# A change to a kernel

A Trainium2 kernel in Tile. Each change is traced through the code before it is run; then its result is given, and at the end why.

## The inputs

From the reference program:

~~~python
D_MODEL = 1024
BATCH = 1
SEQ = 512
DEPTH = 2
N_META = 16
MIX_WIDTH = D_MODEL
FOX_WIDTH = MIX_WIDTH // 2
RET_WIDTH = MIX_WIDTH - FOX_WIDTH
FOX_HEAD_DIM = 64
FOX_HEADS = FOX_WIDTH // FOX_HEAD_DIM
RET_HEADS = 4
RET_HEAD_DIM = RET_WIDTH // RET_HEADS
D_FF = -(-8 * D_MODEL // (3 * 256)) * 256
BLOCK_Q = 128
RET_CHUNK = 128
ROPE_BASE = 10000.0
EPS = 1e-6
FGATE_BIAS_MEAN = 3.0
RET_LOG_GAMMA = tuple(math.log(1.0 - 2.0 ** (-5 - h)) for h in range(RET_HEADS))
IN_SIZES = (FOX_WIDTH, FOX_WIDTH, FOX_WIDTH, FOX_HEADS, RET_WIDTH, RET_WIDTH, RET_WIDTH, RET_WIDTH)
IN_COLS = sum(IN_SIZES)
SPLIT_POINTS = tuple(int(v) for v in np.cumsum(IN_SIZES)[:-1])
kernel_name = "hymba_fox_retnet_hybrid"
_drawn_inputs = setup_inputs
def setup_inputs(seed: int = 0) -> dict:
    key = jax.random.key(seed)
    ks = jax.random.split(key, 12)
    f32 = jnp.float32
    x = jax.random.normal(ks[0], (BATCH, SEQ, D_MODEL), f32)
    meta_tokens = jax.random.normal(ks[1], (N_META, D_MODEL), f32)
    attn_norm = 1.0 + 0.02 * jax.random.normal(ks[2], (DEPTH, D_MODEL), f32)
    w_in = jax.random.normal(ks[3], (DEPTH, D_MODEL, IN_COLS), f32) * D_MODEL ** -0.5
    b_fgate = FGATE_BIAS_MEAN + 0.5 * jax.random.normal(ks[4], (DEPTH, FOX_HEADS), f32)
    ret_gn = 1.0 + 0.02 * jax.random.normal(ks[5], (DEPTH, RET_WIDTH), f32)
    w_out = jax.random.normal(ks[6], (DEPTH, MIX_WIDTH, D_MODEL), f32) * MIX_WIDTH ** -0.5
    ffn_norm = 1.0 + 0.02 * jax.random.normal(ks[7], (DEPTH, D_MODEL), f32)
    w_gate = jax.random.normal(ks[8], (DEPTH, D_MODEL, D_FF), f32) * D_MODEL ** -0.5
    w_up = jax.random.normal(ks[9], (DEPTH, D_MODEL, D_FF), f32) * D_MODEL ** -0.5
    w_down = jax.random.normal(ks[10], (DEPTH, D_FF, D_MODEL), f32) * D_FF ** -0.5
    final_norm = 1.0 + 0.02 * jax.random.normal(ks[11], (D_MODEL,), f32)
    return {"x": x, "meta_tokens": meta_tokens, "attn_norm": attn_norm, "w_in": w_in,
            "b_fgate": b_fgate, "ret_gn": ret_gn, "w_out": w_out, "ffn_norm": ffn_norm,
            "w_gate": w_gate, "w_up": w_up, "w_down": w_down, "final_norm": final_norm}
def setup_inputs(seed=0):
    import zlib
    import numpy as np
    out = dict(_drawn_inputs(seed))
    spreads = {}
    factors = {'ret_gn': 4.224, 'ffn_norm': 2.727, 'final_norm': 2.824}
    for name, (base, spread) in spreads.items():
        noise = np.random.default_rng([zlib.crc32(name.encode()), seed]).standard_normal(out[name].shape)
        drawn = base * np.exp(spread * noise) if base else spread * noise
        out[name] = __import__('jax').numpy.asarray(drawn.astype(out[name].dtype))
    for name, factor in factors.items():
        out[name] = (out[name] * factor).astype(out[name].dtype)
    return out
~~~

## The kernel

This version passes the check below. Parts that the changes do not touch are left out, as marked.

~~~python
import math
from contextlib import ExitStack
import numpy as np
import concourse.bass as bass
import concourse.tile as tile
from concourse import mybir
from concourse._compat import with_exitstack
F32 = mybir.dt.float32
F32R = mybir.dt.float32r
AF = mybir.ActivationFunctionType
ALU = mybir.AluOpType
D = 1024
NK = D // 128
SEQ = 512
META = 16
T = SEQ + META
DEPTH = 2
FH = 8
FP = FH // 2
RH = 4
DFF = 2816
NF = DFF // 128
ROUNDS = ((0, 2), (2, 6), (6, 10), (10, 14), (14, 18), (18, 22))
PLAIN = 2
SEVENTHS = (1, 2, 3, 4)
SEVEN = (0, 1, 2, 3)
HB = NK // 2
EPS = 1e-6
NBLK = SEQ // 128
TP = 128 * (NBLK + 1)
GAMMA = tuple(1.0 - 2.0 ** (-5 - h) for h in range(RH))
NEG = -1.0e30
HALF = T // 2
PSTEP = 416
UP = 1
LEAD = 14
@with_exitstack
def hybrid_kernel(ctx, tc, x_t, w_in, w_fl, w_out, w_gate, w_up, w_down, vecs, b_fg, rope, decay, mask, ident, out_t):
    nc = tc.nc
    const = ctx.enter_context(tc.tile_pool(name="const", bufs=1))
    state = ctx.enter_context(tc.tile_pool(name="state", bufs=1))
    wp = ctx.enter_context(tc.tile_pool(name="wp", bufs=2))
    tmp = ctx.enter_context(tc.tile_pool(name="tmp", bufs=2))
    h = [state.tile([128, T], F32, name=f"h{k}") for k in range(NK)]
    idt = const.tile([128, 128], F32, name="idt")
    msk = const.tile([128, T], F32, name="msk")
    pick = const.tile([32 + FH, FH], F32, name="pick")
    vec = const.tile([128, vecs.shape[1]], F32, name="vec")
    nc.scalar.dma_start(vec, vecs)
    bfg = const.tile([FH, DEPTH], F32, name="bfg")
    ones = const.tile([128, 128], F32R, name="ones")
    nc.vector.memset(ones.bitcast(F32), 1.0)
    wide = tmp.tile([128, T], F32R, name="wide", tag="sg", bufs=1)[:, 0:512]
    nc.vector.memset(wide.bitcast(F32), 1.0)
    epsc = const.tile([128, 1], F32, name="epsc")
    nc.vector.memset(epsc, EPS)
# ... lines 57 to 63 stand in the diff
        if side in phase:
            old, cm = phase.pop(side)
            cm.__exit__(None, None, None)
            phase.pop(old)
        if name:
            cm = tc.tile_pool(name=name, bufs=1, side=side, reuse_waits="tile")
            phase[side] = name, cm
            phase[name] = cm.__enter__()
    def enter_att(l):
        enter("att")
        enter("fox", "right")
        q_tiles[:] = [phase["fox"].tile([128, T], F32R, name=f"qo{s}") for s in range(2)]
        k_tiles[:] = [phase["fox"].tile([128, T], F32R, name=f"kc{s}") for s in range(2)]
        f_tiles[:] = [phase["fox"].tile([32 + FH, T], F32R, name="fs")]
        for s in range(2):
            rest = slice(64 * (1 - s), 64 * (2 - s))
            zero(l, k_tiles[s][rest].bitcast(F32))
            nc.gpsimd.memset(q_tiles[s][rest].bitcast(F32), 1.0)
        zero(l, f_tiles[0].bitcast(F32))
        p_tiles[:] = [phase["fox"].tile([128, PSTEP * NBLK + 128], F32, name="pr")]
        zero(l, ends(p_tiles[0])[96:128, :, META:2 * META])
        v_tiles[:] = [phase["fox"].tile([128, TP], F32, name=f"pd{i}") for i in range(2)]
        for t in v_tiles:
            zero(l, t[:, T:TP])
        t_tiles[:] = [phase["fox"].tile([128, NBLK + 1, T], F32R, name=f"pt{i}") for i in "hl"]
        for t in t_tiles:
            nc.gpsimd.memset(corners(t).bitcast(F32), 0.0)
        if l == 0:
            nc.gpsimd.memset(t_tiles[0][:, 4, 0:META].bitcast(F32), 0.0)
# ... lines 93 to 98 stand in the diff
    def ends(t):
        return t.rearrange("p (n c) -> p n c", c=2 * META)[:, 4::(PSTEP + 128) // (2 * META)]
    def corners(t):
        return t.rearrange("p j c -> p (j c)").rearrange("p (n c) -> p n c", c=META)[:, ::(T + 128) // META]
    def repeat(vt, c0, n, at):
        nc.scalar.copy(vt[:, at:at + 32 * n].rearrange("p (n c) -> p n c", c=32)[:, :, 0:META],
                       vt[:, c0:c0 + META].unsqueeze(1).broadcast_to([128, n, META]))
    def zero(l, t):
        nc.gpsimd.memset(t, 0.0)
    def take(lst, key):
        t = lst[rot[key] % len(lst)]
        rot[key] += 1
        return t
    def sv(t, real, p0=0, p1=128):
        if real:
            return t[p0:p1, META:T]
        return t[p0:p1, 0:T].rearrange("p (a b) -> p a b", a=2)
    def pv(ps, real, p0=0, p1=128):
        if real:
            return ps[p0:p1, 0, 0:SEQ]
        return ps[p0:p1, :, 0:HALF]
    def pieces(real):
        if real:
            return [(META, T)]
        return [(0, HALF), (HALF, T)]
    def vcol(c):
        return vec[:, c:c + 1]
    def split(hi, lo, src, pinned=False):
        return [pin(f, pinned).ins for f in (nc.scalar.copy(hi, src), nc.vector.tensor_sub(lo, src, hi.bitcast(F32)))]
    jobs = []
    later = set()
    def fetch(j):
        job = jobs[j]
        if "load" in job:
            job["load"]()
        elif "raw" not in job:
            n = job["src"].shape[1]
            job["raw"] = wp.tile([128, NK, 128], F32, name="raw", tag="raw", bufs=4)
            if j > 1:
                nc.sync.dma_start(job["raw"], job["src"]) if n == NK else \
                    nc.sync.dma_start(job["raw"][:, 0:n], job["src"])
    def slot(i):
        pool, n, size = (phase["ring"], f"f{i - 2}", HB) if i > 1 else (wp, f"{i}", NK)
        return [pool.tile([128, size, 128], F32R, name=p + n, tag=p + n, bufs=1) for p in ("whi", "wlo")]
    def wring():
        rot[""] += 1
        return slot((rot[""] - 1) % 2)
    def convert(j, upto=NK, pinned=False):
        if j >= len(jobs):
            return
        job = jobs[j]
        fetch(j)
        if "make" in job:
            if "w" not in job:
                n = job["n"]
                hi, lo = job["home"]() if "home" in job else slot(job["slot"])
                job["w"] = [(NK, hi, lo)]
                job["make"](hi[:, 0:n], lo[:, 0:n])
            return
        n = job["src"].shape[1]
        if "w" not in job:
            job["w"] = job["own"]() if job["own"] else \
                [(NK, *wring())]
            job["split"] = 0
        sub = nc.gpsimd.tensor_sub if job["pool"] else nc.vector.tensor_sub
        while job["split"] < min(n, upto):
            c0 = job["split"]
            c1 = min(n, c0 + (2 if j < 2 and c0 < 4 else 4))
            size, hi, lo = job["w"][c0 // job["w"][0][0]]
            o = c0 % size
            hi, lo = hi[:, o:o + c1 - c0], lo[:, o:o + c1 - c0]
            marks, after, before = job["after"] or (None, None, None)
            with tc.high_priority() if j == 5 else tc.issue_after(marks[after]) if after else ExitStack():
                pin(nc.scalar.copy(hi, job["raw"][:, c0:c1]), pinned)
            step = 1 if job["pool"] else c1 - c0
            with tc.issue_after(marks[before]) if before else ExitStack():
                for c in range(0, c1 - c0, step):
                    pin(sub(lo[:, c:c + step], job["raw"][:, c0 + c:c0 + c + step], hi[:, c:c + step].bitcast(F32)), pinned)
            job["split"] = c1
    def dense_steps(src, parts, pool=False, banks=False, ahead=(1, 4), own=None, wait=None, far=False, after=None):
        j = len(jobs)
        jobs.append({"src": src, "pool": pool, "own": own, "after": after})
        def chunk(k0, k, n, xs, cols, ps, done):
            def go():
                convert(j)
                if k == 0:
                    t = [psum_a() for _ in cols] if banks else psum()
# ... lines 186 to 197 left out
                for half, at_step in enumerate(ahead):
                    if k0 + k == at_step:
                        convert(j + 1, 4 * half + 4)
                        if far:
                            convert(j + 2, 4 * half + 4)
# ... lines 203 to 226 left out
    def banks(ffn):
        for cm in reversed(phase.pop("banks", [])):
# ... lines 229 to 231 left out
        phase["banks"] = cms = [tc.tile_pool(name=n, bufs=k, space=bass.MemoryType.PSUM, reuse_waits="tile") for n, k in (("psd", 2), ("psa", 4))]
        for n, cm in zip(("psd", "psa"), cms):
            phase[n] = cm.__enter__()
        rot.update(psd=0, psa=0, ffn=ffn)
    def bank_tile(key, n, i, shape):
        tag, bufs = key, n
# ... lines 238 to 242 left out
        return phase[key].tile([128, *shape], F32, name=tag, tag=tag, bufs=bufs)
    def psum(i=None):
        return bank_tile("psd", 2, i, (2, 512))
    def psum_a(i=None):
        return bank_tile("psa", 4, i, (512,))
    tags = {"tq": ("w", 4), "xsw": ("w", 4), "sq": ("w", 4), "sd": ("w", 4), "ol": ("w", 4), "z": ("w", 4),
            "z2": ("w", 4), "sqh": ("sqh", 1), "sql": ("sql", 1), "ge": ("nwt", 1), "r": ("w", 4),
            "sg": ("sg", 1), "R": ("R", 1), "nwt": ("nwt", 1), "ss": ("nwt", 1)}
    def tt(name, dt=F32):
        tag, bufs = tags[name]
        return tmp.tile([128, T], dt, name=name, tag=tag, bufs=bufs)
    def at(tag, dt=F32R, shape=(128, T), bufs=None):
        return phase["att"].tile(list(shape), dt, name=tag, tag=tag, bufs=bufs)
    def fft(tag, dt=F32R, shape=(128, T), bufs=None):
        return phase["ffn"].tile(list(shape), dt, name=tag, tag=tag, bufs=bufs)
    def col_parts(src, cols, pinned=False):
        c_all = slice(cols[0][0], cols[-1][1])
        sh = tt("sqh", F32R)
        sl = tt("sql", F32R)
        split(sh[:, c_all], sl[:, c_all], src[:, c_all], pinned)
        return sh, sl
    def first_rounding(st):
        c = slice(0, T)
        sh, sl = st["parts"] = tt("sqh", F32R), tt("sql", F32R)
        st["rounding"] = pin(nc.scalar.copy(sh[:, c], st["acc"][:, c])).ins
        pin(nc.vector.tensor_sub(sl[:, c], st["acc"][:, c], sh[:, c].bitcast(F32)))
    def col_rstd(parts, n, cols, rname, pinned=False, aside=False, mark=None):
        c_all = slice(cols[0][0], cols[-1][1])
        views = [psum_a()[:, 0:c1 - c0] for c0, c1 in cols]
# ... lines 272 to 274 left out
        with tc.high_priority():
            r = tt(rname)
            a = tt("nwt")
            for v, (c0, c1) in zip(views, cols):
                pin(nc.scalar.activation(r[:, c0:c1], v, AF.Ln, bias=epsc, scale=1.0 / n), pinned)
            if aside:
                t = tt("sq")
                for v, (c0, c1) in zip(views, cols):
                    nc.scalar.copy(t[:, c0:c1], v)
# ... lines 284 to 294 left out
    REAL = ((META, T),)
# ... lines 296 to 299 left out
    def scale_split(st, gcol, cols, then=None):
# ... lines 301 to 314 left out
    def squares(st, cols, pinned=False, att=True):
        c = slice(cols[0][0], cols[-1][1])
        acc = tt("ss")
        for k in range(NK):
# ... lines 319 to 322 left out
            else:
                sq = tt("sq")
# ... lines 325 to 327 left out
                with ExitStack() if att else tc.high_priority():
# ... lines 329 to 332 left out
        with ExitStack() if att else tc.high_priority():
            st["parts"] = col_parts(acc, cols)
    def rstd(st, cols, rname="R", pinned=False):
        st["R"] = col_rstd(st["parts"], D, cols, rname, pinned)
    def mix_tile(i):
        return at(f"mxh{i}"), at(f"mxl{i}")
# ... lines 339 to 343 left out
    def gate_weights(l, st, pinned=False):
        st["wf"] = [at(f"mx{p}2", shape=(128, HB, 128)) for p in "hl"]
# ... lines 346 to 348 left out
    def forget_gates(l, st):
# ... lines 350 to 352 left out
        else:
            for t, src in ((bfg, b_fg), (idt, ident), (msk[:, T - 128:T], mask)):
                nc.sync.dma_start(t, src)
            nc.vector.tensor_add(pick, idt[0:32 + FH, 0:FH], idt[0:32 + FH, 32:32 + FH])
        wf = st["wf"]
        psf = [psum_a() for _ in FULL]
# ... lines 359 to 363 left out
        z = tt("z")[0:FH]
        z2 = tt("z2")[0:FH]
        for ps, (c0, c1) in zip(psf, FULL):
            with ExitStack() if l else tc.high_priority():
                with ExitStack() if l else tc.issue_after(st["rounding"]):
                    nc.scalar.copy(z2[:, c0:c1], ps[32:32 + FH, 0:c1 - c0])
                nc.vector.tensor_add(z[:, c0:c1], ps[0:FH, 0:c1 - c0], z2[:, c0:c1])
        st["z"] = z
    def forget_sums(l, st):
        z = st["z"]
        z2 = tt("z2")[0:FH]
        with ExitStack() if l else tc.high_priority():
# ... lines 376 to 381 left out
            nc.scalar.copy(f_tiles[0][0:FH], z2)
            nc.vector.tensor_sub(f_tiles[0][32:32 + FH], z2, f_tiles[0][0:FH].bitcast(F32))
# ... lines 384 to 389 left out
    def transpose_into(src, offs):
        out = []
        for j0 in range(0, len(offs), 4):
            grp = offs[j0:j0 + 4]
            ps = psum_a()
            for j, o in enumerate(grp):
                nc.tensor.transpose(ps[:, 128 * j:128 * j + 128], src[:, o:o + 128], idt)
            out.append((j0, len(grp), ps[:, 0:128 * len(grp)].rearrange("p (j q) -> p j q", j=len(grp))))
        return out
    def fox_dense(l, g, ly, real, st):
        QC = REAL if real else FULL
        first = l + g == 0
        def q_done(ps):
            tq = ps if first else tt("tq")
            with tc.high_priority() if first else ExitStack():
                nc.vector.scalar_tensor_tensor(sv(tq, real), sv(ps, real) if first else pv(ps, real), RSC / 8.0, sv(ly["R"], real), ALU.mult, ALU.mult)
            st["q"] = []
            for s in range(2):
                t = at(f"qs{s}")
                a0, a1 = ROWS[s]
                b0, b1 = ROWS[1 - s]
                for o in (q_tiles[s], t):
                    nc.scalar.copy(sv(o, real, a0, a1), sv(tq, real, a0, a1))
                nc.vector.tensor_sub(sv(t, real, b0, b1), sv(tq, real, a0, a1), sv(q_tiles[s], real, a0, a1).bitcast(F32))
                st["q"].append((q_tiles[s], t))
        def k_done(ps):
            tk = ps if first else tt("tq")
            nc.vector.scalar_tensor_tensor(sv(tk, False), sv(ps, False) if first else pv(ps, False), RSC, sv(ly["R"], False), ALU.mult, ALU.mult)
            st["k"] = []
            for s in range(2):
                kc = k_tiles[s]
                kx = at(f"kx{s}")
                a0, a1 = ROWS[s]
                b0, b1 = ROWS[1 - s]
                nc.scalar.copy(kc[a0:a1, :], tk[a0:a1, :])
                nc.scalar.copy(kx[b0:b1, :], tk[a0:a1, :])
                nc.vector.tensor_sub(kx[a0:a1, :], tk[a0:a1, :], kc[a0:a1, :].bitcast(F32))
                hd = 2 * g + s
                own, of = kc[b0:b0 + 32 + FH, :], f_tiles[0].bitcast(F32)
                if g:
                    nc.gpsimd.tensor_scalar(own, of, pick[:, hd:hd + 1], 0.0, ALU.mult, ALU.add)
                elif s:
                    nc.scalar.activation(own, of, AF.Copy, scale=pick[:, hd:hd + 1])
                else:
                    with tc.high_priority():
                        nc.vector.tensor_scalar(own, of, pick[:, hd:hd + 1], 0.0, ALU.mult, ALU.add)
                st["k"].append((kc, kx))
        def v_done(ps):
            vt = v_tiles[0]
            for t, (c0, c1) in zip(ps, FULL):
                nc.vector.scalar_tensor_tensor(vt[:, c0:c1], t[:, 0:c1 - c0], RSC, ly["R"][:, c0:c1],
                                               ALU.mult, ALU.mult)
            repeat(vt, SEQ, 1, SEQ + 32)
            if not real:
                repeat(vt, 0, 2, SEQ + 64)
            st["vt"] = vt
        def own():
            return [(HB, *[at(f"mx{p}{i}", shape=(128, HB, 128)) for p in "hl"]) for i in range(2)]
        return [dense_steps(w_in[l, 3 * g + i], [(0, lambda k: ly["x"][k], NK, c, f)], g > 0 or (i == 2 and not first), i == 2,
                            ((), (6, 6))[i] if first and i < 2 else (1, 4), own if first and i == 2 else None, ly["wait"] if first and i < 2 else None)
                for i, (c, f) in enumerate(((QC, q_done), (FULL, k_done), (FULL, v_done)))]
    def fox_steps(g, st, ly, real):
        blocks = list(range(0 if real else -1, NBLK))
        todo = [(s, b) for s in range(2) for b in blocks]
        info = {}
        def values():
            st["v"] = [at(f"vv{s}", shape=(128, 5, 128)) for s in range(2)]
            for j0, n, p3 in transpose_into(st["vt"], KOFF):
                for s in range(2):
                    v = st["v"][s][:, j0:j0 + n]
                    a0, a1 = ROWS[s]
                    b0, b1 = ROWS[1 - s]
                    nc.scalar.copy(v[:, :, a0:a1], p3[:, :, a0:a1])
                    nc.vector.tensor_sub(v[:, :, b0:b1], p3[:, :, a0:a1], v[:, :, a0:a1].bitcast(F32))
            st["mt"] = at("mixt", F32)
        def span(b):
            nq = META if b < 0 else 128
            nk = META if b < 0 else META + 128 * (b + 1)
            return nq, nk, (0 if b < 0 else META + 128 * b)
        def scores(s, b):
            nq, nk, q0 = span(b)
            m0 = T - max(nk, 128)
            segs = FULL if nk == T else ((0, nk),)
            pt = take(pm_tiles, "pm") if b < 0 else p_tiles[0][:, PSTEP * b:PSTEP * b + nk]
            mins = []
            normalise()
            for c0, c1 in segs:
                sc = psum_a()
                for i, (qq, kk) in enumerate(zip(st["q"][s], st["k"][s])):
                    nc.tensor.matmul(sc[0:nq, 0:c1 - c0], qq[:, q0:q0 + nq], kk[:, c0:c1],
                                     start=(i == 0), stop=(i == 1))
                nm = tmp.tile([128, 1], F32, name="nmax", tag="nmax", bufs=6)
                with tc.high_priority():
                    nc.vector.tensor_tensor_reduce(pt[0:nq, c0:c1], sc[0:nq, 0:c1 - c0], msk[0:nq, m0 + c0:m0 + c1],
                                                   -1.0, 3.0e38, ALU.add, ALU.min, nm[0:nq])
                mins.append(nm)
            nmax = mins[0]
            if len(mins) > 1:
                nc.vector.tensor_tensor(nmax, mins[0], mins[1], ALU.min)
# ... lines 489 to 497 stand in the diff
            if b == blocks[-1]:
                st["ends"] = at("pe", F32, (32, NBLK, 32), 2)
                nc.vector.transpose(st["ends"], ends(p_tiles[0])[96:128])
# ... lines 501 to 510 stand in the diff
                nc.vector.reciprocal(rs, rs)
                nc.vector.tensor_scalar_mul(pr, pr, rs)
        def turn(s, b):
            nq, nk, q0 = span(b)
            pth, ptl = t_tiles
            if (s, b) == todo[-2]:
                normalise()
            if b < 0:
                e = at("pm", F32, (128, 32))[64:96]
                nc.vector.transpose(e, info[s, b])
                nc.scalar.copy(pth[64:64 + META, 4, 0:META], e[0:META, 0:META])
                nc.vector.tensor_sub(pth[96:96 + META, 4, 0:META], e[0:META, 0:META], pth[64:64 + META, 4, 0:META].bitcast(F32))
                return
            for j0, n, p3 in transpose_into(info[s, b], [128 * j for j in range(b + 1)]):
                split(pth[:, j0:j0 + n, q0:q0 + nq], ptl[:, j0:j0 + n, q0:q0 + nq], p3[:, :, 0:nq])
            if b == blocks[-1]:
                e = st["ends"][0:META, :, 32 - META:32]
                nc.scalar.copy(corners(pth)[0:META, 1:], e)
                nc.vector.tensor_sub(corners(ptl)[0:META, 1:4], e[:, 0:3], corners(pth)[0:META, 1:4].bitcast(F32))
                nc.vector.tensor_sub(pth[32:32 + META, 4, SEQ:T], e[:, 3], pth[0:META, 4, SEQ:T].bitcast(F32))
        def product(s):
            mt, v, pt = st["mt"], st["v"][s], t_tiles
            a0, a1 = ROWS[s]
            b0, b1 = ROWS[1 - s]
            ol = tt("ol")
            if not real:
                po = psum_a()
                nc.tensor.matmul(po[:, 0:META], v[:, 4, :], pt[0][:, 4, 0:META], start=True, stop=True)
                with tc.high_priority():
                    nc.scalar.copy(ol[a0:a1, 0:META], po[b0:b1, 0:META])
                    nc.vector.tensor_add(mt[a0:a1, 0:META], po[a0:a1, 0:META], ol[a0:a1, 0:META])
            po = psum_a()
            for j in range(5):
                c0 = max(0, KOFF[j] - META)
                for i, pp in enumerate(pt if j < 4 else pt[:1]):
                    nc.tensor.matmul(po[:, c0:SEQ], v[:, j, :], pp[:, j, META + c0:T],
                                     start=(j == 0 and i == 0), stop=(j == 4))
            with tc.high_priority():
# ... lines 549 to 558 stand in the diff
        steps = []
        n = len(todo)
        lag = 3
        for i in range(n + lag):
            if i < n:
                steps.append(lambda a=todo[i]: scores(*a))
            if i == 1:
                steps.append(values)
            if i >= lag:
                s, b = todo[i - lag]
                if s == 1 and b == blocks[0]:
                    steps.append(late(lambda: product(0)))
                steps.append(lambda a=(s, b): turn(*a))
        steps.append(lambda: product(1))
        cut = len(steps) - lag - 1
        return steps[:cut], steps[cut:]
    KOFF = (0, 128, 256, 384, SEQ)
    KLEN = (128, 128, 128, 128, META)
    def ret_dense(l, hd, ly, real, st, which, other):
        QC = REAL if real else FULL
        def rope_done(nm, rl):
            def go(ps):
                xsw = tt("xsw")
                nc.scalar.copy(sv(xsw, rl, 0, 64), pv(ps, rl, 64, 128))
                nc.scalar.copy(sv(xsw, rl, 64, 128), pv(ps, rl, 0, 64))
                nc.vector.tensor_mul(sv(xsw, rl), sv(xsw, rl), sv(ly["sr"], rl))
                t1 = tt("tq")
                nc.vector.tensor_mul(sv(t1, rl), pv(ps, rl), sv(ly["cr"], rl))
                nc.vector.tensor_add(sv(t1, rl), sv(t1, rl), sv(xsw, rl))
                th = at(nm + "h")
                tl = at(nm + "l")
                split(sv(th, rl), sv(tl, rl), sv(t1, rl))
                st[nm] = (th, tl)
            return go
        def v_done(ps):
            vr = v_tiles[1]
            nc.vector.scalar_tensor_tensor(sv(vr, False), pv(ps, False), RSC, sv(ly["R"], False), ALU.mult, ALU.mult)
            repeat(vr, SEQ, 2, SEQ + 32)
            st["vr"] = vr
        def g_done(ps):
            sg = tt("sg")
            nc.vector.scalar_tensor_tensor(sv(sg, real), pv(ps, real), RSC, sv(ly["R"], real), ALU.mult, ALU.mult)
            st["sg"] = sg
            if hd > 1:
                with tc.issue_after(other["rounded"]) if hd == 2 else ExitStack():
                    silu(sv(sg, real), LOGS)
                return
            u, v = sv(tt("ge"), real), sv(at("gr", F32), real)
            x = sv(sg, real)
            nc.vector.tensor_scalar_max(u, x, -80.0)
            nc.scalar.activation(u, u, AF.Exp, scale=-1.0)
            nc.scalar.activation(v, u, AF.Ln, bias=onec)
            nc.scalar.activation(v, v, AF.Exp, scale=-1.0)
            st["open"] = u, v, x
        base = 3 * FP + 4 * hd
        job = {"q": (0, QC, rope_done("rq", real)), "k": (1, FULL, rope_done("rk", False)),
               "v": (2, FULL, v_done), "g": (3, QC, g_done)}
        return sum([dense_steps(w_in[l, base + job[c][0]], [(0, lambda k: ly["x"][k], NK, job[c][1], job[c][2])], True)
                    for c in which], [])
    def ret_steps(l, hd, st, real):
        QC = REAL if real else FULL
        qlo = META if real else 0
        kept = {}
        def values():
            vh = at("rvh", shape=(128, 5, 128))
            vl = at("rvl", shape=(128, 5, 128))
            mean = tmp.tile([128, 5, 1], F32, name="mean", tag="mean")
            for j0, n, p3 in transpose_into(st["vr"], KOFF):
                c = tt("sq")[:, 0:128 * n].rearrange("p (j d) -> p j d", j=n)
                mn = mean[:, j0:j0 + n]
                with tc.high_priority():
                    nc.vector.tensor_reduce(mn, p3, axis=mybir.AxisListType.X, op=ALU.add)
                    nc.vector.scalar_tensor_tensor(c, mn.broadcast_to([128, n, 128]), -1.0 / 128.0, p3, ALU.mult, ALU.add)
                if j0 < 4:
                    split(vh[:, j0:j0 + n], vl[:, j0:j0 + n], c)
                else:
                    nc.scalar.copy(vh[0:64, 4], c[0:64, 0])
                    nc.scalar.copy(vl[64:128, 4], c[64:128, 0])
                    nc.vector.tensor_sub(vh[64:128, 4], c[64:128, 0], vl[64:128, 4].bitcast(F32))
            st["rv"] = (vh, vl)
        def q_start(j):
            return max(qlo, KOFF[j] if j < 4 else SEQ)
        def scores(grp):
            if grp[0] == 0:
                dec = at("dec", F32, (128, T), 1)
# ... lines 644 to 647 left out
            sd = tt("sd")
# ... lines 649 to 651 left out
            for j in grp:
# ... lines 653 to 656 left out
                for c0, c1 in (((0, HALF), (HALF, n)) if n > 512 else ((0, n),)):
                    if ps is None or n > 512:
                        ps = psum_a()
# ... lines 660 to 669 left out
            sh = at("rsh", bufs=3)
            sl = at("rsl", bufs=3)
            full = used if kn == 128 else used - n
            with tc.high_priority() if hd == RH - 1 and grp[0] == 2 else ExitStack():
                st["rounded"] = nc.scalar.copy(sh[:, 0:full], sd[:, 0:full]).ins
                nc.vector.tensor_sub(sl[:, 0:full], sd[:, 0:full], sh[:, 0:full].bitcast(F32))
            if full < used:
                e = end_tiles[hd % 2]
                d4 = sd[0:kn, full:used]
                nc.scalar.copy(e[0:kn], d4)
                nc.vector.tensor_sub(e[32:32 + kn], d4, e[0:kn].bitcast(F32))
                nc.scalar.copy(e[64:64 + kn], d4)
                kept["e"] = e
            kept["t", grp[0]] = (sh, sl)
        def product(grp):
            vh, vl = st["rv"]
            if grp[0] == 0:
                st["po"] = psum_a()
                st["d"] = at("d", F32, bufs=2)
            po, d = st["po"], st["d"]
            for j in grp:
                used, g0 = kept[j]
                q0 = q_start(j)
                qa = max(q0, META)
                sh, sl = kept["t", g0]
                if j == 4:
                    nc.tensor.matmul(po[:, SEQ - META:SEQ], vh[:, 4, :], kept["e"], start=False, stop=True)
                else:
                    for i, (a, b) in enumerate(((vh, sh), (vh, sl), (vl, sh))):
                        nc.tensor.matmul(po[:, qa - META:SEQ], a[:, j, :], b[:, used + qa - q0:used + T - q0],
                                         start=(j == 0 and i == 0), stop=False)
                if j == 0 and not real:
                    pm = psum_a()
                    for i, (a, b) in enumerate(((vh, sh), (vh, sl), (vl, sh))):
                        nc.tensor.matmul(pm[:, 0:META], a[:, 0, :], b[:, 0:META], start=(i == 0), stop=(i == 2))
                    nc.scalar.copy(d[:, 0:META], pm[:, 0:META])
                if j == 4:
                    nc.scalar.copy(d[:, META:T], po)
                    sq = tt("sq")
                    if hd == RH - 1:
                        sh, sl = tt("sqh", F32R), tt("sql", F32R)
# ... lines 711 to 727 left out
        def head_norm():
            d = st["d"]
            r = col_rstd(st["parts"], 128, QC, "r", aside=hd == 2 and not real, mark=st)
            gn = tmp.tile([128, 1], F32, name="gn", tag="gn")
# ... lines 732 to 740 left out
    def add_h(m, real, after=None):
# ... lines 742 to 751 left out
    def out_proj(l, rnd, mix, real, after=None):
        cols = REAL if real else FULL
        xs = lambda k: mix[k]["mix"]
        def spent(m2):
            tags = {1: ("qs0", "qs1", "kx0", "kx1"), 2: ("rqh", "rql", "rkh", "rkl")}[m2]
            return lambda: [(HB, *[at(t, shape=(128, HB, 128)) for t in tags[2 * i:2 * i + 2]]) for i in range(2)]
# ... lines 758 to 760 left out
    def ffn(l, st, real, last):
        QC = REAL if real else FULL
        t0 = META if real else 0
# ... lines 764 to 767 left out
        held = []
# ... lines 769 to 773 left out
        def g_done(f):
            def go(ps):
                sg = tt("sg")
# ... lines 777 to 785 left out
        def u_done(f):
            def go(ps):
                u = tt("tq")
# ... lines 789 to 795 left out
        def x_forms(k):
            def go():
# ... lines 798 to 800 left out
                sc = two(tt("z"))
# ... lines 802 to 858 left out
        def splits(hi, lo, src):
            nc.scalar.copy(hi, src)
# ... lines 861 to 900 left out
        def fourth_form(r, k):
            if k == 0:
                forms[r] = [tt("sqh", F32R), tt("sql", F32R)]
# ... lines 904 to 911 left out
        class Pair:
# ... lines 913 to 943 left out
            def bank(self, n):
                def go():
                    if n not in self.t:
# ... lines 947 to 949 left out
                        else:
                            self.t[n] = psum_a(spare(n in (2, 4)))
                    return self.t[n]
                return go
            def move(self, n, back):
                def go():
# ... lines 956 to 960 left out
                    with tc.high_priority():
                        nc.scalar.copy(o, v) if back else nc.scalar.copy(v, o)
# ... lines 963 to 980 left out
        class Unit:
# ... lines 982 to 991 left out
            def load(self):
                if "a" not in self.t:
                    for n, src, pool, tag, bufs in (("a", w_gate, wp, "raw", 4), ("b", w_up, phase["ffn"], "fraw", 2)):
# ... lines 995 to 1025 left out
            def bank(self, n):
                def go():
                    if n not in self.t:
                        if "order" not in st:
                            st["order"], st["zy"] = [rot["psa"] + i for i in range(4)], rot["psd"]
                        if n == "x":
                            self.t["x"] = psum_a(st["order"][self.f % 2])
# ... lines 1033 to 1037 left out
            def keep(self, i):
                def go():
                    z, y, x = (self.bank(n)()[:, 0:w] for n in "zyx")
                    with tc.high_priority():
                        if i == 0:
                            nc.scalar.copy(z, x)
                        elif i == 1:
                            self.t["e"] = fft("e", F32, (128, 272), 2)[:, 0:w]
                            nc.scalar.copy(self.t["e"], y)
# ... lines 1047 to 1051 left out
            def gated(self):
                sg = self.t["sg"] = tt("sg")
# ... lines 1054 to 1057 left out
                u = self.t["u"] = tt("tq")
# ... lines 1059 to 1079 left out
            def rows(self):
# ... lines 1081 to 1112 left out
        def quarter(j, p, f0, i, col):
            t = {}
            o = two(h[2 * p + i])[:, col]
            def bank():
                if not t:
                    t[0] = psum_a(spare(col))
                return t[0]
            def move(back):
                def go():
                    v = bank()[:, 0:w]
                    with tc.high_priority():
                        nc.scalar.copy(o, v) if back else nc.scalar.copy(v, o)
# ... lines 1125 to 1129 left out
        def down(j, m, f0, f1):
# ... lines 1131 to 1133 left out
            def chunk(k):
                def go():
                    if k == 0:
                        ps.append([psum_a() for _ in HC] if banks else psum())
# ... lines 1138 to 1164 left out
        for r, (f0, f1) in enumerate(ROUNDS):
            for f in range(f0, f1):
# ... lines 1167 to 1169 left out
                    steps += dense_steps(w_gate[l, f], [(0, xs, NK, QC, g_done(f) if f else held.append)], banks=f == 1, own=apart if f else own, far=f == 1, after=st["after"][2 * f])
                    steps += dense_steps(w_up[l, f], [(0, xs, NK, QC, u_done(f))], far=f == 0, after=st["after"][1 + 2 * f])
# ... lines 1172 to 1182 left out
                y, x2, x3, y2, x4 = u.rows()
# ... lines 1184 to 1210 left out
        else:
# ... lines 1212 to 1228 left out
            for c0, c1 in (PA, PB):
                for m in range(NK):
                    ps = []
                    def bank(ps=ps, m=m, c0=c0):
                        if not ps:
# ... lines 1234 to 1237 left out
                            else:
                                ps.append(psum_a())
# ... lines 1240 to 1248 left out
            def square_b(m):
                if m == 0:
                    t, t2 = (fft("S", F32, (128, 4, w), 2) for _ in range(2))
                    fin["one"] = [t[:, i, 0:nb] for i in range(3)]
                    fin["acc"], fin["rb"], fin["tb"] = (t2[:, i, 0:nb] for i in range(3))
                    d = fin["acc"]
                elif m < NK - 3:
                    fin["sq", m] = d = tt("sq")[:, 0:nb]
# ... lines 1257 to 1261 left out
            def out(y, r, k, c0, c1):
                pair = r.unsqueeze(1).broadcast_to([128, 2, c1 - c0])
                pin(nc.vector.tensor_mul(y, y, pair))
                nc.sync.dma_start(out_t[k:k + 2, :, c0 - META:c1 - META].rearrange("k p c -> p k c"), y)
            def out_a(k):
                out(fin["ya"][k // HB][:, k % HB:k % HB + 2], fin["ra"], k, *PA)
            def out_b(k):
                out(fin["yb"][:, k:k + 2], fin["rb"], k, *PB)
            def root(r, v):
                pin(nc.scalar.activation(r, v, AF.Abs_reciprocal_sqrt, bias=epsc, scale=1.0 / D))
            def newton(i, r, v, a):
                if i == 0:
                    pin(nc.scalar.activation(a, r, AF.Square) if r is fin.get("rb") else nc.vector.tensor_mul(a, r, r))
# ... lines 1275 to 1278 left out
            def sums(v, parts):
                for i, t in enumerate(parts):
                    nc.tensor.matmul(v, ones if t.dtype == F32R else ones.bitcast(F32), t, start=(i == 0), stop=(i == len(parts) - 1))
            def after_a():
                fin["ya"] = [fft(f"th{i}", F32, (128, HB, na)) for i in range(2)]
                fin["yb"] = fft("tl0", F32, (128, NK, nb))
                acc = tt("ss")
                for m in range(NK):
                    sq = tt("sq") if m else acc
# ... lines 1288 to 1291 left out
                hi, lo = tt("sqh", F32R), tt("sql", F32R)
                nc.scalar.copy(hi[:, ca], acc[:, ca])
# ... lines 1294 to 1300 left out
            def after_2():
                fin["va"] = psum_a()[:, 0:na]
                sums(fin["va"], fin["a"][0:2])
# ... lines 1304 to 1324 left out
            def after_7():
                square_b(7)
                v = psum_a()[:, 0:nb]
                sums(v, [fin["one"][0], fin["acc"]] + fin["one"][1:])
# ... lines 1329 to 1332 left out
                root(fin["rb"], v)
                newton(0, fin["rb"], v, fin["tb"])
                scale_b(4, 5, 6, 7)
                for i in range(1, 3):
                    newton(i, fin["rb"], v, fin["tb"])
# ... lines 1338 to 1351 left out
    def layer(l):
# ... lines 1353 to 1357 left out
        def ropes():
            for i, n in enumerate(("cr", "sr")):
                t = at(n, F32)
# ... lines 1361 to 1371 left out
        def start():
            if l == 0:
                idle = psum_a()
# ... lines 1375 to 1409 left out
        def aside():
            for i, (ps, done) in enumerate(ly["wait"]):
                t = tt("tq")
                pin(nc.scalar.copy(sv(t, False), pv(ps, False)))
# ... lines 1414 to 1418 left out
        sums = [lambda: forget_sums(l, ly)]
        plan = [lambda: banks(False), lambda: enter_att(l), start]
        if l == 0:
            plan += [lambda: squares(ly, FULL, True, False)] + qk[:-2] + [first_parts] + gates + qk[-2:] + stats + [aside] + sums + [scaled] * 2
        else:
            plan += [lambda: squares(ly, FULL)] + q[:7] + stats + q[7:] + gates + sums + k
# ... lines 1425 to 1471 left out
def kernel(x, meta_tokens, attn_norm, w_in, b_fgate, ret_gn, w_out, ffn_norm, w_gate, w_up, w_down, final_norm):
# ... lines 1473 to 1516 left out
    args.append(nc.dram_tensor("out_t", (NK, 128, SEQ), F32, kind="ExternalOutput").ap())
# ... lines 1518 to 1521 left out
    return np.ascontiguousarray(o.reshape(D, SEQ).T).reshape(1, SEQ, D)
~~~

## The check

Each version is built for the chip and then run in the instruction-level simulator with its race detector on. The run must end, and the outputs must be finite and agree with the reference within bounds. A version can fail by a data race, a semaphore race, a deadlock, NaN or inf, wrong values, a read of memory that it has not written, or a refusal by the build. The simulator fills memory that was never written with NaN and refuses most reads of bytes that still belong to an earlier tile. Tile gives a tile its slot at its first write; tiles of one tag take their slots in the order in which the code first writes them, while other ready work may be reordered; a deadlock over slots is found when the kernel is built. The race detector takes semaphore waits and drains, with what follows from them, as order. Queue order serves between TensorE's matmuls and transposes, except in the row-tile case below; on another engine it does not order a compute instruction's write after an earlier compute instruction's read, whatever the distance. It also counts as data races, when nothing orders them, two engines on one PSUM bank and 32-partition quadrant, reads included; two matmuls from different row tiles of one tiling mode into one bank and quadrant; and two Pool instructions in which different Q7 cores both read or both write the same 16 partitions, the cores being counted from each operand's start partition. A wait on an engine's compute instruction covers its earlier compute instructions. Most reads of SBUF or PSUM bytes last written under another tensor's name are refused, padding included.

## Change 1, to the kernel above

~~~diff
--- before.py
+++ after.py
@@ -57,7 +57,7 @@
     onec = const.tile([128, 1], F32, name="onec")
     nc.vector.memset(onec, 1.0)
     nc.gpsimd.memset(msk[:, 0:T - 128], 0.0)
-    p_tiles, t_tiles, pm_tiles, v_tiles, end_tiles, q_tiles, k_tiles, f_tiles = [], [], [], [], [], [], [], []
+    p_tiles, t_tiles, pm_tiles, v_tiles, end_tiles, q_tiles, k_tiles, f_tiles, sum_tiles = [], [], [], [], [], [], [], [], []
     rot = {"pm": 0, "": 0}
     phase = {}
     def enter(name, side="left"):
@@ -93,6 +93,8 @@
         pm_tiles[:] = [phase["att"].tile([32, 32], F32, name=f"pm{i}") for i in range(2)] if l == 0 else []
         for t in pm_tiles:
             zero(l, t)
+        sum_tiles[:] = [phase["att"].tile([128, NBLK, 32], F32, name="ssum")]
+        zero(l, sum_tiles[0])
         end_tiles[:] = [phase["att"].tile([128, META], F32R, name=f"re{i}") for i in range(2)]
         for t in end_tiles:
             zero(l, t.bitcast(F32))
@@ -489,9 +491,7 @@
             if b < 0:
                 rsum = tmp.tile([META, 1], F32, name="rsum", tag="rsum", bufs=4)
             else:
-                if (s, b) == (0, 0):
-                    st["sums"] = tmp.tile([128, NBLK, 2], F32, name="sums", tag="sums")
-                rsum = st["sums"][:, b, s:s + 1]
+                rsum = sum_tiles[0][:, b, s:s + 1]
             pr = pt[0:nq, 0:nk]
             nc.scalar.activation(pr, pr, AF.Exp, bias=nmax[0:nq], scale=-1.0, accum_out=rsum)
             info[s, b] = pt
@@ -501,10 +501,15 @@
             if b < 0:
                 info["open"] = (pr, rsum)
             elif (s, b) == todo[-1]:
-                nc.vector.reciprocal(st["sums"], st["sums"])
-                st["rows"] = tt("tq")
-                nc.scalar.copy(st["rows"][:, 0:SEQ].rearrange("p (b s d) -> p b s d", b=NBLK, s=2),
-                               st["sums"].unsqueeze(3).broadcast_to([128, NBLK, 2, 64]))
+                sums = sum_tiles[0]
+                nc.vector.reciprocal(sums[:, :, 0:2], sums[:, :, 0:2])
+                rows = tt("tq")[0:32, 0:SEQ].rearrange("s (b t) -> s b t", b=NBLK)
+                for q in range(0, 128, 32):
+                    nc.vector.transpose(rows[:, :, q:q + 32], sums[q:q + 32])
+                st["rows"] = at("sall", F32, (128, SEQ))
+                for half in range(2):
+                    nc.scalar.dma_start(st["rows"][64 * half:64 * half + 64],
+                                        rows[half:half + 1].rearrange("s b t -> s (b t)").unsqueeze(1).broadcast_to([1, 64, SEQ]))
         def normalise():
             if "open" in info:
                 pr, rs = info.pop("open")
@@ -549,10 +554,7 @@
                 nc.scalar.copy(ol[a0:a1, META:T], po[b0:b1, :])
                 nc.vector.tensor_add(mt[a0:a1, META:T], po[a0:a1, :], ol[a0:a1, META:T])
             if s == 1:
-                rb = psum_a()
-                for b in range(NBLK):
-                    nc.tensor.transpose(rb[:, 128 * b:128 * b + 128], st["rows"][:, 128 * b:128 * b + 128], idt)
-                nc.vector.tensor_mul(mt[:, META:T], rb, mt[:, META:T])
+                nc.vector.tensor_mul(mt[:, META:T], st["rows"], mt[:, META:T])
                 mh, ml = mix_tile(2 * (g % 2))
                 split(sv(mh, real), sv(ml, real), sv(mt, real))
                 st["mix"] = (mh, ml)
~~~

### Trace

1. The diff, in order.
   - A list `sum_tiles` is added.
   - `enter_att` allocates `ssum`, [128, 4, 32] F32, in pool `att`, and zeroes it on Pool.
   - `rsum` for b >= 0 becomes `sum_tiles[0][:, b, s:s+1]`. The `tmp` tile `sums` goes.
   - At `todo[-1]`: reciprocal on columns 0:2, four DVE transposes into a `tq` tile, then two ACT-queue DMAs into the new `att` tile `sall`, [128, 512]. The ACT copy that built `rows` goes.
   - `product(1)`: four TensorE transposes and one `psum_a` bank go. The multiply reads `st["rows"]` in SBUF.

2. Who writes the bytes of `ssum` before a full-width read? `zero(l, sum_tiles[0])` writes all 4*32 = 128 floats of every partition, under the name `ssum`. The accumulators then write columns s = 0 and 1 of each b.
   - First trip (s,b) = (0,0): float 0. Middle trip (0,3): float 96. Last trip (1,3): float 97.
   - `nq` is 128 for b >= 0, so all 128 partitions are filled.
   - The transposes read columns 2..31 as zeros, never inverted, because the reciprocal takes only `[:, :, 0:2]`. No NaN or inf arises there.

3. Does the accumulator add onto the zero or onto the previous g's reciprocal? The old tile `sums` was fresh and uninitialised for each g, so the accumulator output must have overwritten. With g = 1, floats 0, 1, 32, 33 and so on hold reciprocals and are replaced the same way. Columns 2..31 keep their zeros for the whole phase. No stale value survives.

4. Is the reuse across g ordered? The ACT accumulator write of g+1 meets the DVE transpose reads of g. Tile tracks both accesses on one tile and emits the wait. In program order the reciprocal and transposes of g stand in its last `scores`. With n = 8 and lag = 3, `cut` drops only the last three turns and `product(1)`, so the last `scores` lies in the first part and precedes the scores of g+1. With n = 10 in layer 0 the count is the same. The tile going from two slots to one costs waiting, not correctness.

5. The transposes: q = 0, 32, 64, 96. The input `sums[q:q+32]` is [32, 4, 32] and the output `rows[:, :, q:q+32]` is [32, 4, 32] with a step of 128 floats between blocks. The existing `nc.vector.transpose(st["ends"], ends(...)[96:128])` uses the same 3-D form, with a strided source and a different start partition. The Trainium skill's VectorE page says the engine transposes in 32x32 blocks, SBUF to SBUF. Hence rows[s, b, q+t] = sums[q+t, b, s]. At q = 96, t = 31, b = 3: column 3*128 + 127 = 511, inside SEQ. The four trips cover columns 0..511 on partitions 0..31 without a gap, so the DMA reads only written bytes of the `tq` tile.

6. Same-engine order: the reciprocal feeds the transposes on DVE at a short distance. The VectorE page warns that the drain does not make that read safe. Both are ordinary Tile instructions outside a critical section, so the read-after-write receives its semaphore. Transposes to DMA is DVE to ACT queue, also tracked.

7. The DMA: the source is `rows[half:half+1]`, partition 0 or 1, viewed [1, 512], then [1, 64, 512] with step 0 in the middle. Dim 0 is the partition and the later dims stay in that row, as the DMA page asks. The same page allows a source to repeat. The destination `st["rows"][64*half : 64*half+64]` is [64, 512] with each element named once. Element counts agree: 64*512 = 32768 on both sides, in the same order. The ranks differ, [1, 64, 512] against [64, 512]. No printed line shows whether the builder demands equal shapes; this stays a small open risk. dtype is F32 on both sides, so no cast needs SWDGE. Descriptors are about 64 runs of 2 KiB, far under 65,535.

8. Do values land on the right rows? Formerly column s*64+d of each 128-column block became partition s*64+d after the TensorE transpose, and column 128b+t was the query. Now partition 64*half+d holds 1/sum of head `half`, column 128b+t. These are the same mapping and values. The multiply covers `mt[:, META:T]`, 512 wide, equal to `sall`. Its two SBUF inputs both start at partition 0, so no quadrant mismatch. Both halves of `sall` are written before the multiply, which waits on both DMAs.

9. Could slots deadlock? `sall` has one slot. The DMA of g+1 needs `product(1)` of g to have read it. The `vv` tiles also have one slot, are read by `product(1)` of g, and are rewritten by `values` of g+1 at i == 1, before the last scores of g+1. The passing order thus already puts `product(1)` of g earlier. The `tq` tile is now released after the two DMAs instead of being held to `product(1)`, which eases tag `w`. The `psa` rotation loses one take. Later takes shift by one, but the FFN code reads `rot["psa"]` after `rot.update(psd=0, psa=0...)` in `banks`, so the counter is reset on entry to the phase.

10. PSUM: the removed bank had TensorE writes and a DVE read. The new path touches no PSUM, and no wait needed by another bank leaves with it. `idt` is still used by the other transposes.

11. Pool: the memset on `ssum` starts at partition 0, so its cores own the partitions they write, like the neighbouring full-height memsets. The race rule is not met between these full-height memsets.

12. Space: `att` grows by 512 + 2048 = 2560 bytes per partition, and `tmp` gives back the small `sums` slots. Printed tiles already come to more than 200 KiB in the attention phase, but tags in left-out lines prevent a full total. A refusal for space is possible but not shown.

13. Forecast: numbers, initialisation and order all close. The riskiest new access is the broadcast DMA from one partition of `tq`. Its bytes are all written by `nc.vector.transpose(rows[:, :, q:q+32], sums[q:q+32])`, and the source repeat is legal. What remains is a build refusal over DMA ranks or space. A pass is more likely.

Verdict before the run: it passes the check (chance of passing: 75 in 100).

### Result

The version passed the check.

## Why change 1 passed

A near version deadlocked:

~~~text
DeadlockException: Deadlock detected!
Tile sr_980 (needed by I-981, InstStreamTranspose from kernel.py::508) is waiting for a slot of tag 'sr' (without tag= or offset=, a tile's tag is its name) of pool 'att' (bufs=1); all of that tag's slots are held by sr_535.
Tile dec_3153 (needed by I-3154, InstDMACopy from kernel.py::646) is waiting for a slot of tag 'dec' (without tag= or offset=, a tile's tag is its name) of pool 'att' (bufs=1); all of that tag's slots are held by dec_1847.
[cut]
~~~

From that version to this one:

~~~diff
--- before.py
+++ after.py
@@ -94,5 +94,5 @@
         for t in pm_tiles:
             zero(l, t)
-        sum_tiles[:] = [phase["att"].tile([128, 32], F32, name="sm")]
+        sum_tiles[:] = [phase["att"].tile([128, NBLK, 32], F32, name="ssum")]
         zero(l, sum_tiles[0])
         end_tiles[:] = [phase["att"].tile([128, META], F32R, name=f"re{i}") for i in range(2)]
@@ -492,5 +492,5 @@
                 rsum = tmp.tile([META, 1], F32, name="rsum", tag="rsum", bufs=4)
             else:
-                rsum = sum_tiles[0][:, NBLK * s + b:NBLK * s + b + 1]
+                rsum = sum_tiles[0][:, b, s:s + 1]
             pr = pt[0:nq, 0:nk]
             nc.scalar.activation(pr, pr, AF.Exp, bias=nmax[0:nq], scale=-1.0, accum_out=rsum)
@@ -503,12 +503,12 @@
             elif (s, b) == todo[-1]:
                 sums = sum_tiles[0]
-                nc.vector.reciprocal(sums[:, 0:2 * NBLK], sums[:, 0:2 * NBLK])
-                rows = at("sr", F32, (32, 128))
+                nc.vector.reciprocal(sums[:, :, 0:2], sums[:, :, 0:2])
+                rows = tt("tq")[0:32, 0:SEQ].rearrange("s (b t) -> s b t", b=NBLK)
                 for q in range(0, 128, 32):
-                    nc.vector.transpose(rows[:, q:q + 32], sums[q:q + 32])
-                st["rows"] = at("sb", F32, (128, SEQ))
+                    nc.vector.transpose(rows[:, :, q:q + 32], sums[q:q + 32])
+                st["rows"] = at("sall", F32, (128, SEQ))
                 for half in range(2):
-                    nc.scalar.dma_start(st["rows"][64 * half:64 * half + 64].rearrange("d (b t) -> d b t", b=NBLK),
-                                        rows[NBLK * half:NBLK * half + NBLK].partition_broadcast(64))
+                    nc.scalar.dma_start(st["rows"][64 * half:64 * half + 64],
+                                        rows[half:half + 1].rearrange("s b t -> s (b t)").unsqueeze(1).broadcast_to([1, 64, SEQ]))
         def normalise():
             if "open" in info:
~~~

The easiest place to break was the slot taken by the turned reciprocals. Pool `att` gives one slot per tag unless `bufs` is passed, and `at` uses its first argument as both name and tag. The rope table is made by `for i, n in enumerate(("cr", "sr")): t = at(n, F32)`, and later `ret_dense` multiplies read it as `ly["sr"]`.

The near version wrote `rows = at("sr", F32, (32, 128))`. Its message says that `sr_980`, needed by the `InstStreamTranspose`, waits while `sr_535` holds the only slot of tag 'sr'. `sr_535` is likely the rope table, whose remaining readers come after the transpose in the code. The `dec` line is likely a consequence.

This version takes `tt("tq")[0:32, 0:SEQ]`, a rotating tag with four slots, and `sall` and `ssum` are names no printed `att` tile uses. The rule comes from the message. The data also holds: `zero(l, sum_tiles[0])` fills columns 2..31, the four transposes fill all 512 columns, and partition `64*half+d` receives the reciprocal of head `half`. The simulator pass settles nothing about a chip.

The trace in hindsight. The forecast was right. Steps 2, 5, 7 and 8 carried it: every byte the DMAs read is written, and the mapping is unchanged. Step 9 tested slots for `sall`, `vv` and `tq` but did not compare the new tile names with other tags of `att`, the fault the near version met. Step 12 is false: "more than 200 KiB". The printed tiles of that phase recount to about 185 KiB per partition; the normalised inputs and other tiles stand in left-out lines. The result settles the doubts of steps 7 and 12: the builder took [1, 64, 512] into [64, 512], and the space sufficed. Step 9's counter reset rested partly on left-out FFN lines.

To carry over. When a change adds a tile to a one-slot pool whose tags default to names, compare its name with every live tile of that pool, including names built in loops such as `("cr", "sr")`, and see when the holder's last reader comes.
